# A change to a kernel

A Trainium2 kernel in raw Bass. Each change is traced through the code before it is run; then its result is given, and at the end why.

## The inputs

From the reference program:

~~~python
D_MODEL = 1024
BATCH = 1
SEQ = 512
DEPTH = 2
GLA_HEADS = 4
GLA_DK = 64
GLA_DV = 128
GLA_GATE_RANK = 16
GLA_GATE_TAU = 16.0
GLA_CHUNK = 64
ATT_HEADS = 8
ATT_HD = 64
DILATED_BRANCHES = ((128, 1), (512, 4), (2048, 16))
GLA_QK_W = GLA_HEADS * GLA_DK
GLA_V_W = GLA_HEADS * GLA_DV
ATT_W = ATT_HEADS * ATT_HD
AB_IN_W = 2 * GLA_QK_W + 2 * GLA_V_W + GLA_GATE_RANK + 3 * ATT_W
AB_OUT_W = GLA_V_W + ATT_W
D_RNN = 1024
RNN_BLOCKS = 8
RNN_BLOCK_W = D_RNN // RNN_BLOCKS
CONV_W = 4
LRU_C = 8.0
PEER_HEADS = 8
PEER_NKEYS = 128
PEER_EXPERTS = PEER_NKEYS * PEER_NKEYS
PEER_DQ = 256
PEER_TOPK = 16
PEER_BLOCK = 128
NORM_EPS = 1e-6
N_EVEN = (DEPTH + 1) // 2
N_ODD = DEPTH // 2
kernel_name = "hybrid_gla_dilated_rglru_peer"
_drawn_inputs = setup_inputs
def setup_inputs(seed: int = 0) -> dict:
    key = jax.random.key(seed)
    ks = jax.random.split(key, 24)
    nrm = jax.random.normal
    D = D_MODEL
    lru_u = jax.random.uniform(ks[14], (N_ODD, D_RNN), minval=0.9, maxval=0.999)
    lru_a = lru_u ** (1.0 / LRU_C)
    return {
        "x": nrm(ks[0], (BATCH, SEQ, D), jnp.float32),
        "mix_norm": 1.0 + 0.02 * nrm(ks[1], (DEPTH, D)),
        "ffn_norm": 1.0 + 0.02 * nrm(ks[2], (DEPTH, D)),
        "ab_w_in": nrm(ks[3], (N_EVEN, D, AB_IN_W)) * D ** -0.5,
        "gla_w_alpha": nrm(ks[4], (N_EVEN, GLA_GATE_RANK, GLA_QK_W)) * GLA_GATE_RANK ** -0.5,
        "gla_b_alpha": 0.1 * nrm(ks[5], (N_EVEN, GLA_QK_W)),
        "gla_head_gain": 1.0 + 0.02 * nrm(ks[6], (N_EVEN, GLA_V_W)),
        "ab_w_out": nrm(ks[7], (N_EVEN, AB_OUT_W, D)) * AB_OUT_W ** -0.5,
        "c_w_in": nrm(ks[8], (N_ODD, D, 2 * D_RNN)) * D ** -0.5,
        "c_conv_w": nrm(ks[9], (N_ODD, CONV_W, D_RNN)) * CONV_W ** -0.5,
        "c_conv_b": 0.02 * nrm(ks[10], (N_ODD, D_RNN)),
        "c_w_rgate": nrm(ks[11], (N_ODD, RNN_BLOCKS, RNN_BLOCK_W, RNN_BLOCK_W)) * RNN_BLOCK_W ** -0.5,
        "c_b_rgate": 0.02 * nrm(ks[12], (N_ODD, D_RNN)),
        "c_w_igate": nrm(ks[13], (N_ODD, RNN_BLOCKS, RNN_BLOCK_W, RNN_BLOCK_W)) * RNN_BLOCK_W ** -0.5,
        "c_b_igate": 0.02 * nrm(ks[15], (N_ODD, D_RNN)),
        "c_lambda": jnp.log(lru_a) - jnp.log1p(-lru_a),
        "c_w_out": nrm(ks[16], (N_ODD, D_RNN, D)) * D_RNN ** -0.5,
        "peer_w_query": nrm(ks[17], (DEPTH, D, PEER_HEADS * PEER_DQ)) * D ** -0.5,
        "peer_sub_keys": nrm(ks[18], (DEPTH, PEER_HEADS, 2, PEER_NKEYS, PEER_DQ // 2)) * (PEER_DQ // 2) ** -0.5,
        "peer_u": nrm(ks[19], (DEPTH, PEER_EXPERTS, D)) * D ** -0.5,
        "peer_v": nrm(ks[20], (DEPTH, PEER_EXPERTS, D)) * (PEER_HEADS * PEER_TOPK) ** -0.5,
        "final_norm": 1.0 + 0.02 * nrm(ks[21], (D,)),
    }
def setup_inputs(seed=0):
    import zlib
    import numpy as np
    out = dict(_drawn_inputs(seed))
    spreads = {}
    factors = {'ffn_norm': 6.536,
     'gla_b_alpha': 2.842,
     'gla_head_gain': 5.704,
     'c_b_rgate': 64.0,
     'c_b_igate': 39.407,
     'final_norm': 7.54}
    for name, (base, spread) in spreads.items():
        noise = np.random.default_rng([zlib.crc32(name.encode()), seed]).standard_normal(out[name].shape)
        drawn = base * np.exp(spread * noise) if base else spread * noise
        out[name] = __import__('jax').numpy.asarray(drawn.astype(out[name].dtype))
    for name, factor in factors.items():
        out[name] = (out[name] * factor).astype(out[name].dtype)
    return out
~~~

## The kernel

This version passes the check below. Parts that the changes do not touch are left out, as marked.

~~~python
import math
from contextlib import ExitStack
import numpy as np
import concourse.bass as bass
from concourse import mybir
F32 = mybir.dt.float32
I32 = mybir.dt.int32
U32 = mybir.dt.uint32
ALU = mybir.AluOpType
ACT = mybir.ActivationFunctionType
AX = mybir.AxisListType
P = 128
D = 1024
KD = D // P
T = 512
NT = T // P
EPS = 1e-6
BC = 256
GH, GDK, GDV, GRANK, GCHUNK = 4, 64, 128, 16, 64
# ... lines 20 to 27 left out
PH, PK, NKEYS = 8, 16, 128
HK = PH * PK
# ... lines 30 to 32 left out
TB = 32
# ... lines 34 to 39 left out
NCAND = _at
class Scope:
    def __init__(self, nc, name):
        self.nc, self.name, self.stack = nc, name, ExitStack()
# ... lines 44 to 48 left out
    def sb(self, name, shape, dt=F32):
        return self.stack.enter_context(self.nc.sbuf_tensor(f"{self.name}_{name}", shape, dt))
    def at(self, name, place, shape, dt=F32):
# ... lines 52 to 54 left out
    def sem(self, name):
        return self.nc.alloc_semaphore(f"{self.name}_{name}")
    def block(self):
        return self.stack.enter_context(self.nc.Block())
ROOM = 48312
BUFS = 7
QUADS = P // TB
SHARE = HK // QUADS
HALF = T // 2
class Room:
    def __init__(self, nc, s, words):
        self.s, self.words, self.next = s, words, 0
        self.base = nc.lookup_mloc(s.sb("room", [P, words])).addr
    def part(self, name, first, shape, dt=F32):
        assert first + math.prod(shape[1:]) <= self.words, (name, first, shape)
        return self.s.at(name, self.base + first * 4, shape, dt)
    def sb(self, name, shape, dt=F32):
        first = self.next
        self.next = first + -(-math.prod(shape[1:]) // 8) * 8
        return self.part(name, first, shape, dt)
# ... lines 75 to 84 stand in the diff
        at_pick = room.next
        self.pick = [room.sb(f"pick{k}", [P, PK, NCAND]) for k in range(2)]
        self.topf = room.part("topf", at_pick, [P, 4, PK])
        self.spare = room.part("cand_left", at_pick + PK * NCAND, [P, 2, NCAND])
        self.top = room.sb("top", [P, 2 * PH, PK])
        self.topi = room.sb("topi", [P, 2 * PH, PK], U32)
# ... lines 91 to 104 stand in the diff
        dve.wait_ge(self.chain, self.links)
        self.nc.vector.memset(self.tick[:], 0.0)
    def best_of(self, dve, lists):
        nc, low, high = self.nc, slice(0, 8), slice(8, 16)
        for values, _, best, _ in lists:
            last = nc.vector.max(best[:, low], values)
        self.link(dve, last)
        for values, copy, best, _ in lists:
            last = nc.vector.match_replace(copy, best[:, low], values, NEG)
        for values, copy, best, at in lists:
            last = nc.vector.max_index(at[:, low], best[:, low], values)
        self.link(dve, last)
        for _, copy, best, _ in lists:
            last = nc.vector.max(best[:, high], copy)
        self.link(dve, last)
        for _, copy, best, at in lists:
# ... lines 121 to 126 left out
    def candidates(self, dve, g):
        nc, halves = self.nc, slice(4 * g, 4 * g + 4)
        self.link(dve, nc.vector.tensor_copy(self.topf[:], self.topi[:, halves]))
        tf = self.topf[:].rearrange("p (h o) k -> p h o k", o=2)
        tv = self.top[:, halves].rearrange("p (h o) k -> p h o k", o=2)
        self.link(dve, nc.vector.tensor_scalar(tf[:, :, 0], tf[:, :, 0], float(NKEYS), None, ALU.mult))
        for src, dst in ((tv, self.cv), (tf, self.ci)):
            for a0, na, nb, at in CAND:
                out = dst[:, :, at:at + na * nb].rearrange("p h (a b) -> p h a b", a=na)
                one = src[:, :, 0, a0:a0 + na].unsqueeze(3).to_broadcast([P, 2, na, nb])
                two = src[:, :, 1, 0:nb].unsqueeze(2).to_broadcast([P, 2, na, nb])
                last = nc.vector.tensor_tensor(out, one, two, ALU.add)
        self.link(dve, last)
    def greatest(self, dve, g):
        self.best_of(dve, [(self.cv[:, k], self.spare[:, k], self.best[:, 2 * g + k], self.posi[:, k]) for k in range(2)])
        self.link(dve, self.nc.vector.tensor_copy(self.posf[:], self.posi[:]))
    def places(self, dve):
        at = self.at[:].unsqueeze(1).to_broadcast([P, PK, NCAND])
# ... lines 145 to 148 left out
    def picked(self, dve):
        for k in range(2):
            ids = self.ci[:, k].unsqueeze(1).to_broadcast([P, PK, NCAND])
            last = self.nc.vector.tensor_tensor(self.pick[k][:], self.pick[k][:], ids, ALU.mult)
# ... lines 153 to 166 stand in the diff
    def exponentials(self, act, p, g):
        act.wait_ge(self.diff, p * self.PAIRS + g + 1)
        heads = self.best[:, 2 * g:2 * g + 2]
        self.nc.scalar.activation(heads, heads, ACT.Exp).then_inc(self.exped, 1)
    def gates(self, dve, p, g):
        nc, heads = self.nc, slice(2 * g, 2 * g + 2)
# ... lines 173 to 187 stand in the diff
            self.greatest(dve, g)
        if at == self.STEPS[2]:
            self.places(dve)
        if at == self.STEPS[3]:
            self.picked(dve)
# ... lines 193 to 198 stand in the diff
        self.nc, self.choice, self.ps, self.resid, self.norms = nc, choice, bank, resid, norms
        self.rep = consts["rep"]
        self.uv, self.gain, self.ring = (A["uv0"], A["uv1"]), gain_rows, ring
        self.bufs = len(ring)
        self.hid = room.sb("hid", [P, SHARE])
        self.act_out = room.sb("act_out", [P, SHARE])
        self.lhs = room.sb("lhs", [P, self.bufs, TB])
        self.spread = room.sb("spread", [P, P])
        (self.gain_in, self.spreads, self.copied, self.x_there, self.dotted, self.gelued, self.placed, self.v_done, self.added) = (
# ... lines 208 to 224 stand in the diff
        act.wait_ge(self.norms.scaled, n + 1)
        if p:
            act.wait_ge(self.copied, 2 * (G - QUADS) + 2)
        self.nc.scalar.activation(self.spread[tokens], self.rep[tokens], ACT.Copy, scale=self.norms.rs[tokens, n, p % 2:p % 2 + 1]).then_inc(self.spreads, 1)
    def half(self, G, late):
        a = int(late == (G % 2 == 0))
        return a, 5 + G % 2 + a
    def copy_rows(self, pe, G, late):
        p, j = divmod(G, QUADS)
        (a, b), tokens = self.half(G, late), slice(TB * j, TB * j + TB)
# ... lines 235 to 240 stand in the diff
        dve.wait_ge(self.gain_in, 16 if p < NT else 48)
        dve.wait_ge(self.copied, 2 * G + late + 1)
        self.nc.vector.tensor_tensor(self.ps[:, b], self.ps[:, b], self.gain[p // NT][:, a * T:(a + 1) * T], ALU.mult).then_inc(self.x_there, 1)
    def dot(self, dve, p, k):
        n = p * HK + k
        G, r = divmod(n, SHARE)
        if r == 0:
            dve.wait_ge(self.x_there, 2 * G + 2)
        dve.wait_ge(self.landed[n % self.bufs], (n // self.bufs + 1) * 16)
        row = self.ring[n % self.bufs][:, 0:D].rearrange("p (a d) -> p a d", a=2)
        self.nc.vector.tensor_tensor_reduce(out=row, in0=row, in1=self.ps[:, 5 + G % 2:7 + G % 2], scale=1.0, scalar=0.0, op0=ALU.mult, op1=ALU.add,
                                            accum_out=self.hid[:, r:r + 1]).then_inc(self.dotted, 1)
    def activate(self, act, p, k):
# ... lines 254 to 269 stand in the diff
        tokens = slice(TB * j, TB * j + TB)
        dve.wait_ge(self.v_done, (G + 1) * SHARE)
        for a in range(QUADS):
            rows = self.resid[tokens, p % NT, a * BC:(a + 1) * BC]
            last = self.nc.vector.tensor_tensor(rows, self.ps[TB * a:TB * a + TB, 4, 0:BC], rows, ALU.add)
        last.then_inc(self.added, 1)
    def sum_rows(self, pe, p, k):
        n = p * HK + k
        G, r = divmod(n, SHARE)
        if r == 0 and G:
            pe.wait_ge(self.added, G)
        pe.wait_ge(self.placed, n + 1)
# ... lines 282 to 284 left out
        last.then_inc(self.v_done, 1)
class Weights:
    def __init__(self, nc, s, bufs, bank):
        self.nc, self.bufs, self.ps = nc, bufs, bank
        self.count = len(bufs)
        self.used, self.taken = s.sem("w_used"), s.sem("w_taken")
        self.loaded = [s.sem(f"w_loaded{k}") for k in range(self.count)]
    def load(self, sp, b, src):
        if b >= self.count:
            sp.wait_ge(self.used, b - self.count + 1)
        sp.dma_start(self.bufs[b % self.count], src).then_inc(self.loaded[b % self.count], 16)
    PIECES = 2 * KD
    def product(self, pe, b, xT, by_row, pieces=range(PIECES)):
        nc = self.nc
        w = self.bufs[b % self.count].rearrange("p (k c) -> p k c", k=KD)
        for n in pieces:
            a, d = divmod(n, KD)
            out, cols = self.ps[:, b % 2, a * HALF:(a + 1) * HALF], slice(a * P, (a + 1) * P)
            if n == 0:
                pe.wait_ge(self.loaded[b % self.count], 16 * (b // self.count + 1))
# ... lines 305 to 314 left out
class Norms:
    def __init__(self, nc, s, resid, gains, ident, bank):
        self.nc, self.resid, self.gains, self.ident, self.ps = nc, resid, gains, ident, bank
        self.ss, self.ms, self.root, self.rs = (s.sb(f"n_{x}", [P, 8, 2]) for x in ("ss", "ms", "root", "rs"))
        self.squared, self.mean, self.rooted, self.scaled, self.normed, self.turned, self.x_there = (
            s.sem(f"n_{x}") for x in ("squared", "mean", "rooted", "scaled", "normed", "turned", "x_there"))
    def squares(self, act, n, rows, t):
        c = 2 * (n // 2 % 2) + t
        self.nc.scalar.activation(rows[:, t], self.resid[:, c], ACT.Square, accum_out=self.ss[:, n, t:t + 1]).then_inc(self.squared, 1)
    def rows_scaled(self, act, n, rows):
        act.wait_ge(self.scaled, n + 1)
        for t in range(2):
            c = 2 * (n // 2 % 2) + t
            self.nc.scalar.activation(rows[:, t], self.resid[:, c], ACT.Copy, scale=self.rs[:, n, t:t + 1]).then_inc(self.normed, 1)
# ... lines 329 to 338 left out
    def mean_dve(self, dve, n):
        dve.wait_ge(self.squared, 2 * n + 2)
        self.nc.vector.tensor_scalar(self.ms[:, n], self.ss[:, n], 1.0 / D, EPS, ALU.mult, ALU.add).then_inc(self.mean, 1)
# ... lines 342 to 344 left out
    def turn(self, pe, n, rows):
        for t in range(2):
            pe.wait_ge(self.normed, n + t + 1)
            for d in range(KD):
                at = (d % 2) * HALF + t * P
# ... lines 350 to 352 left out
    def turn_sums(self, pe, n, i):
        if i >= 2:
            pe.wait_ge(self.x_there, KD * n + 2 * (i - 1))
        for d in (2 * i, 2 * i + 1):
            for t in range(2):
                at = (d % 2) * HALF + t * P
                last = self.nc.tensor.transpose(self.ps[:, 2 + i % 2, at:at + P], self.resid[:, 2 * (n // 2 % 2) + t, d * P:(d + 1) * P], self.ident[:])
        last.then_inc(self.turned, 1)
class Tail:
    def __init__(self, nc, s, A, layer, out_blocks, firsts, weights, norms, bank, resid, scores, keys, q, rows, xT, choice):
        self.nc, self.layer, self.firsts, self.w, self.norms, self.ps, self.resid = nc, layer, firsts, weights, norms, bank, resid
        self.out_blocks, self.query_blocks, self.keys_dram = out_blocks, A["w_query"][layer], A["keysT"][layer]
        self.scores, self.keys, self.q, self.rows, self.xT, self.choice = scores, keys, q, rows, xT, choice
        self.keys_in, self.s_done, self.s_taken = (s.sem(f"t{layer}_{x}") for x in ("keys_in", "s_done", "s_taken"))
# ... lines 367 to 382 left out
    def act_q(self, act, hf, i):
# ... lines 384 to 387 left out
        self.nc.scalar.activation(self.q[:, m % 2], self.w.result(b), ACT.Copy).then_inc(self.w.taken, 1)
    def act_scores(self, act, hf, i):
        m = hf * PH + i
        act.wait_ge(self.s_done, m + 1)
        if i == 0 and self.layer:
            act.wait_ge(self.choice.chosen, (2 * hf + 2) * self.choice.PAIRS)
# ... lines 394 to 400 left out
    def out_dve(self, dve, hf, i):
# ... lines 402 to 404 left out
        self.nc.vector.tensor_tensor(out, self.w.result(b), out, ALU.add).then_inc(self.w.taken, 1)
    def rank_dve(self, dve, hf, i):
        dve.wait_ge(self.s_taken, hf * PH + i + 1)
        self.choice.head(dve, 2 * hf, i)
# ... lines 409 to 416 left out
    def pe_query(self, pe, hf, i):
        if i == 0:
            pe.wait_ge(self.norms.x_there, KD * (self.n(hf) + 1))
        self.w.product(pe, self.firsts[hf] + 4 + i, self.xT, False)
        if i:
            self.pe_scores(pe, hf, i - 1)
    def pe_query_piece(self, pe, hf, x):
        i, n = divmod(x, self.w.PIECES)
        if x == 0:
            pe.wait_ge(self.norms.x_there, KD * (self.n(hf) + 1))
        self.w.product(pe, self.firsts[hf] + 4 + i, self.xT, False, (n,))
        if n == 7 and i:
            self.pe_scores(pe, hf, i - 1)
    def pe_scores(self, pe, hf, i):
# ... lines 431 to 436 left out
        for t in range(2):
            for o in range(2):
                at = (2 * t + o) * NKEYS
# ... lines 440 to 442 left out
class First:
# ... lines 444 to 449 left out
    def __init__(self, nc, s, A, weights, norms, bank, resid, ident, place, own, rows):
        self.nc, self.A, self.w, self.norms, self.ps, self.resid, self.ident = nc, A, weights, norms, bank, resid, ident
# ... lines 452 to 469 left out
        self.rows = own("rows", 0, [P, 2, D])
# ... lines 471 to 478 left out
        self.mx, self.nb, self.den, self.rden = (s.sb(f"att_{x}", [P, 2 * 2 * AH]) for x in ("mx", "nb", "den", "rden"))
# ... lines 480 to 488 left out
        self.links = 0
    CONSTS = 16 * 6
    def link(self, dve, ins):
        self.links += 1
        ins.then_inc(self.chain, 1)
        dve.wait_ge(self.chain, self.links)
    def sp_constants(self, sp):
        A = self.A
        for dst, src in ((self.scan_mask[:], A["scan_mask"].partition_broadcast(P)), (self.causal[:], A["causal"]), (self.w_alpha[:], A["w_alpha"]),
                         (self.head_gain[:], A["head_gain"].partition_broadcast(P)), (self.w_rank[:], A["w_glr"]), (self.b_alpha[:], A["b_alpha"])):
# ... lines 499 to 539 left out
    def gla_turn_pe(self, pe, g):
# ... lines 541 to 543 left out
        for m in range(GPAIRS):
            for t in range(2):
                at = (m * 2 + t) * P
                last = self.nc.tensor.transpose(self.ps[:, self.T_BANK[g], at:at + P], self.ke[g][:, m, t * P:(t + 1) * P], self.ident[:])
        last.then_inc(self.k_turned, 1)
    def gla_kv_pe(self, pe, g):
        pe.wait_ge(self.rows_there, g + 1)
        pe.wait_ge(self.w.taken, self.until(g, 9))
        for c in range(4 - g):
            r, t = slice(GCHUNK * (c % 2), GCHUNK * (c % 2) + GCHUNK), c // 2
            for h in range(GH):
                m, hh = h // 2, h % 2
                at = m * HALF + t * GDV
# ... lines 557 to 614 left out
    def mix_turn_pe(self, pe, g):
        pe.wait_ge(self.av_taken, (g + 1) * 2 * AH)
        pe.wait_ge(self.gla_done, g + 1)
        for d in range(KD):
            for t in range(2):
                at = (d % 2) * HALF + t * P
# ... lines 621 to 625 left out
    def in_act(self, act, g, i):
# ... lines 627 to 629 left out
        heads, cols = slice(2 * (kind // 3), 2 * (kind // 3) + 2), slice((kind % 2) * HALF, (kind % 2 + 1) * HALF)
# ... lines 631 to 727 left out
    def gla_states_dve(self, dve, g):
# ... lines 729 to 731 left out
        for c in range(chunks):
            for m in range(GPAIRS):
                at = m * HALF + c // 2 * GDV
# ... lines 735 to 785 left out
class Recurrent:
    IN = 2 * RT // 2
    FIRST = (48, 68)
    def __init__(self, nc, s, A, weights, norms, tail, bank, xT, xb, gb, xc, ig, av, rows, wr, wi, experts):
        self.nc, self.A, self.w, self.norms, self.tail, self.ps, self.xT, self.xb, self.gb, self.xc = nc, A, weights, norms, tail, bank, xT, xb, gb, xc
        self.ig, self.av, self.rg, self.rows, self.wr, self.wi, self.experts = ig, av, gb, rows, wr, wi, experts
        self.cw, self.vec, self.sp8 = s.sb("conv_w", [P, RT, CONV]), s.sb("vec", [P, 4, RT]), s.sb("sp8", [P, 8, RT])
        self.hc = s.sb("h_carry", [P, RT])
        self.hx = s.sb("h_first", [P, RT])
        self.mid = bank[:, 2:4].rearrange("p b (a t) -> p (b a) t", a=2)
        (self.loaded, self.chain, self.conved, self.carried, self.g_done, self.gated, self.exps, self.lam_abs, self.lam_exp, self.sp_there,
         self.q_there, self.q_rooted, self.y_there, self.a_squared, self.bent, self.mid_read) = (s.sem(f"rec_{x}") for x in (
             "loaded", "chain", "conved", "carried", "g_done", "gated", "exps", "lam_abs", "lam_exp", "sp_there", "q_there", "q_rooted", "y_there",
             "a_squared", "bent", "mid_read"))
        self.links = 0
    LOADED = 7 * 16
    def link(self, dve, ins):
        self.links += 1
        ins.then_inc(self.chain, 1)
        dve.wait_ge(self.chain, self.links)
    def sp_constants(self, sp):
        A = self.A
        for dst, src in ((self.wr[:], A["w_rgate"]), (self.wi[:], A["w_igate"]), (self.cw[:], A["conv_w"]),
                         (self.vec[:, 0], A["conv_b"]), (self.vec[:, 1], A["b_rgate"]), (self.vec[:, 2], A["b_igate"]),
                         (self.vec[:, 3], A["lam"])):
# ... lines 811 to 825 left out
    def act_x(self, act, hf, i):
# ... lines 827 to 830 left out
        self.nc.scalar.activation(self.xb[:, 2 * i:2 * i + 2, CONV - 1:], self.w.result(b), ACT.Copy).then_inc(self.w.taken, 1)
# ... lines 832 to 837 left out
    def gate_act(self, act, hf, g):
# ... lines 839 to 841 left out
        nc.scalar.activation(self.ig[hf][:, g], self.ps[:, 2 + g % 2, HALF:], ACT.Sigmoid, bias=self.vec[:, 2, g:g + 1]).then_inc(self.gated, 1)
    def decays_act(self, act, hf):
        nc = self.nc
        act.wait_ge(self.sp_there, 1)
        act.wait_ge(self.gated, (hf + 1) * RT)
# ... lines 847 to 862 left out
    def conv_dve(self, dve, hf, h, k):
        nc, x, cw, M = self.nc, self.xb, self.cw, RT // 2
        last = CONV - 1
# ... lines 866 to 873 left out
        for g in range(M * h, M * h + M):
# ... lines 875 to 879 left out
            else:
                nc.vector.scalar_tensor_tensor(self.xc[:, g], tap, part, mid, ALU.mult, ALU.add).then_inc(self.conved, 1)
# ... lines 882 to 886 left out
    def bend_dve(self, dve, hf, h):
# ... lines 888 to 892 left out
        nc.vector.scalar_tensor_tensor(q, q, 1.0, self.mid, ALU.add, ALU.mult).then_inc(self.q_there, 1)
# ... lines 894 to 944 left out
    def gates_pe(self, pe, hf, g):
# ... lines 946 to 948 left out
        if g >= 2:
            pe.wait_ge(self.gated, hf * RT + g - 1)
# ... lines 951 to 954 left out
class Final:
    def __init__(self, nc, s, resid, out, rows, gain, experts):
        self.nc, self.resid, self.rows, self.gain, self.experts = nc, resid, rows, gain, experts
        self.out = out.rearrange("(t p) d -> p t d", p=P)
        self.ss, self.ms, self.root, self.rs = (s.sb(f"f_{x}", [P, NT]) for x in ("ss", "ms", "root", "rs"))
        self.squared, self.mean, self.rooted, self.scaled, self.there, self.stored = (s.sem(f"f_{x}") for x in (
            "squared", "mean", "rooted", "scaled", "there", "stored"))
    def sp(self, sp):
        for c in range(NT):
            sp.wait_ge(self.there, c + 1)
            sp.dma_start(self.out[:, c], self.rows[:, c]).then_inc(self.stored, 16)
        sp.wait_ge(self.stored, NT * 16)
    def squares_act(self, act, c):
        act.wait_ge(self.experts.added, QUADS * (NT + c + 1))
        self.nc.scalar.activation(self.rows[:, c], self.resid[:, c], ACT.Square, accum_out=self.ss[:, c:c + 1]).then_inc(self.squared, 1)
# ... lines 970 to 972 left out
    def mean_dve(self, dve, c):
        dve.wait_ge(self.squared, c + 1)
        self.nc.vector.tensor_scalar(self.ms[:, c:c + 1], self.ss[:, c:c + 1], 1.0 / D, EPS, ALU.mult, ALU.add).then_inc(self.mean, 1)
    def dve(self, dve, c):
        nc = self.nc
        dve.wait_ge(self.rooted, c + 1)
        nc.vector.reciprocal(self.rs[:, c:c + 1], self.root[:, c:c + 1]).then_inc(self.scaled, 1)
# ... lines 980 to 988 stand in the diff
def pair_at(q, g):
    return SECOND[g] if q == 1 else LATER[q % 2][g]
def head_at(q, i):
# ... lines 992 to 996 left out
def trunk(nc, A, out):
    with Scope(nc, "main") as s:
# ... lines 999 to 1001 left out
        iota = s.sb("iota", [P, P])
        bank = s.ps("bank", [P, 8, T])
        room = Room(nc, s, ROOM)
        part = room.part
        scores = part("scores", 0, [P, NT, 2 * PH, NKEYS])
        place = lambda name, at, shape, dt=F32: part(name, 8192 + at, shape, dt)
        own = lambda name, at, shape: [part(f"{name}{k}", 4096 * k + at, shape) for k in range(2)]
# ... lines 1009 to 1015 stand in the diff
        ring = room.sb("ring", [P, BUFS, 2 * D])
        mix0 = First(nc, s, A, weights, norms, bank, resid, ident, place, own, ring[:, 0].rearrange("p (t d) -> p t d", t=2))
        keys = place("keys", 12800, [P, 2 * PH * NKEYS])
        tail0 = Tail(nc, s, A, 0, A["w_out0"], (12, 36), weights, norms, bank, resid, scores, keys, place("q0", 4096, [P, 2, 2, HALF]),
# ... lines 1020 to 1027 left out
        experts = Experts(nc, s, choice, A, consts, bank, resid, norms, gain_rows, [ring[:, k] for k in range(BUFS)], room)
# ... lines 1029 to 1031 left out
        loaded = [s.sem(f"loaded{k}") for k in range(2)]
# ... lines 1033 to 1035 left out
        def _(sp):
            x = A["x"].rearrange("(t p) d -> p t d", p=P)
            sp.dma_start(resid[:, 0:2], x[:, 0:2]).then_inc(loaded[0], 16)
            sp.dma_start(ident[:], A["ident"]).then_inc(loaded[0], 16)
            sp.dma_start(gains[:], A["gains"]).then_inc(loaded[0], 16)
            for i in range(2):
                mix0.sp_in(sp, 0, i)
            mix0.sp_constants(sp)
            sp.dma_start(resid[:, 2:4], x[:, 2:4]).then_inc(loaded[1], 16)
            sp.dma_start(iota[:], A["iota"].partition_broadcast(P)).then_inc(loaded[1], 16)
            sp.dma_start(consts["rep"][:], A["rep"]).then_inc(loaded[1], 16)
            tail0.sp_keys(sp)
            sp.dma_start(gain_rows[0], A["ffn_rows"][0].partition_broadcast(P)).then_inc(experts.gain_in, 16)
            for g in range(2):
                heads = 0
                for i in range(2 - 2 * g, mix0.IN):
                    mix0.sp_in(sp, g, i)
                    while heads < (2 * (i == mix0.IN - 1) if g else mix0.BIASES[i]):
# ... lines 1054 to 1062 left out
            sp.wait_ge(tail0.s_done, 2 * PH)
            mix1.sp_constants(sp)
            tail1.sp_keys(sp)
            sp.dma_start(gain_rows[1], A["ffn_rows"][1].partition_broadcast(P)).then_inc(experts.gain_in, 16)
            sp.dma_start(gain_rows[2], A["final_norm"].partition_broadcast(P)).then_inc(experts.gain_in, 16)
            for hf in range(2):
                for i in range(mix1.IN):
                    mix1.sp_in(sp, hf, i)
                for i in range(4):
                    tail1.sp_out(sp, hf, i)
                tail1.sp_query(sp, hf)
# ... lines 1074 to 1079 stand in the diff
            act.wait_ge(loaded[0], 48)
            for t in range(2):
                norms.squares(act, 0, mix0.rows[0], t)
            norms.root_mean(act, 0)
# ... lines 1084 to 1103 left out
            mix0.gla_root_act(act, 0)
            mix0.mix_turn_act(act, 0)
            for i in range(4):
                tail0.act_gains(act, 0, i)
            tail0.act_squares(act, 0)
            norms.root_mean(act, 1)
            act.wait_ge(loaded[1], 48)
            for t in range(2):
                norms.squares(act, 2, mix0.rows[1], t)
            norms.root_mean(act, 2)
            norms.rows_scaled(act, 2, mix0.rows[1])
            experts.spread_scale(act, 0)
            for i in range(5):
                tail0.act_q(act, 0, i)
                if i:
# ... lines 1119 to 1125 stand in the diff
                    experts.activate(act, p, k)
                    G, r = divmod(p * HK + k, SHARE)
                    if r == 10 and G + 1 < 2 * NT * QUADS:
                        experts.spread_scale(act, G + 1)
# ... lines 1130 to 1138 stand in the diff
                            tail0.act_scores(act, 0, (1, 3, 7, 12).index(k) + 4)
                        if k in (14, 15):
                            for d in range(4 * (k - 14), 4 * (k - 13)):
# ... lines 1142 to 1212 left out
        def _(dve):
# ... lines 1214 to 1216 left out
            dve.wait_ge(mix0.consts, mix0.CONSTS)
# ... lines 1218 to 1228 left out
            mix0.gla_gated_dve(dve, 0)
            mix0.gla_out_dve(dve, 0)
            for i in range(4):
                tail0.out_dve(dve, 0, i)
            for n in (1, 2):
                norms.mean_dve(dve, n)
                norms.scale_dve(dve, n)
            dve.wait_ge(loaded[1], 48)
            choice.positions()
            for i in range(4):
# ... lines 1239 to 1251 stand in the diff
                hf, q = 0 if p < NT else 1, p + 1
# ... lines 1253 to 1266 stand in the diff
                            if k == head_at(q, i):
                                if q % 2:
                                    choice.head(dve, q % NT, i)
                                else:
# ... lines 1271 to 1294 stand in the diff
                            mix0.gla_scan_dve(dve, 1)
                        if k == IN_AT + 27:
                            mix0.gla_keys_dve(dve, 1)
# ... lines 1298 to 1339 left out
                            mix1.y_dve(dve, hf)
                    if p == 2 * NT - 1:
                        if k in (12, 22, 32):
# ... lines 1343 to 1349 stand in the diff
        @block.tensor
        def _(pe):
            pe.wait_ge(loaded[0], 48)
# ... lines 1353 to 1371 left out
            mix0.out_wait_pe(pe, 0)
            for i in range(4):
                tail0.pe_out(pe, 0, i, mix0.mixT[0])
# ... lines 1375 to 1385 stand in the diff
                    G, r = divmod(p * HK + k, SHARE)
# ... lines 1387 to 1395 stand in the diff
                        if k == 10:
                            tail0.pe_scores(pe, 0, PH - 1)
                        if k == 12:
                            pe.wait_ge(tail0.s_taken, PH)
                            pe.wait_ge(weights.taken, tail0.firsts[0] + 12)
# ... lines 1401 to 1423 left out
                    if p in tails:
                        tail, half = tails[p]
                        if k == 4 and p > 1:
                            pe.wait_ge(mix1.y_there, half + 1)
                            pe.wait_ge(mix1.gated, (half + 1) * RT)
# ... lines 1429 to 1448 left out
def kernel(**inputs):
# ... lines 1450 to 1468 left out
    with np.errstate(divide="ignore"):
# ... lines 1470 to 1472 left out
    causal = np.tile(((j <= i) & (j // GCHUNK == i // GCHUNK)).astype(np.int32), (1, GH))
    arrays = {
        "x": x["x"].reshape(T, D),
        "gains": np.stack([columns(x[n][k]) for n in ("mix_norm", "ffn_norm") for k in range(2)], axis=1),
        "ident": np.eye(P, dtype=np.float32),
        "iota": np.arange(P, dtype=np.float32),
        "rep": np.tile(np.eye(TB, dtype=np.float32), (QUADS, QUADS)),
        "scan_mask": (np.arange(HALF) % GCHUNK != 0).astype(np.float32),
        "causal": causal,
        "att_bias": att_bias.transpose(1, 0, 2),
        "w_glr": w_in[:, at_glr:at_glr + GRANK].reshape(KD, P, GRANK).transpose(1, 0, 2),
        "w_ab": blocks(w_in, [at_aq, at_ak, at_av, at_aq + BC, at_ak + BC, at_av + BC, 0, qk, at_gv, at_gv + BC, at_gg, at_gg + BC]),
# ... lines 1485 to 1505 left out
    feed, A = {}, {}
    for name, a in arrays.items():
        feed[f"in_{name}"] = np.ascontiguousarray(a)
        A[name] = nc.dram_tensor(f"in_{name}", a.shape, mybir.dt.from_np(a.dtype), kind="ExternalInput").ap()
# ... lines 1510 to 1513 left out
~~~

## The check

Each version is built for the chip and then run in the instruction-level simulator with its race detector on. The run must end, and the outputs must be finite and agree with the reference within bounds. A version can fail by a data race, a semaphore race, a deadlock, NaN or inf, wrong values, a read of memory that it has not written, or a refusal by the build. The simulator fills memory that was never written with NaN and refuses most reads of bytes that still belong to an earlier tile.

## Change 1, to the kernel above

~~~diff
--- before.py
+++ after.py
@@ -75,10 +75,8 @@
 class Choice:
     PAIRS = PH // 2
     EACH = 2 * PK // QUADS
-    def slots(self, g, j):
-        return slice(SHARE * j + self.EACH * g, SHARE * j + self.EACH * (g + 1))
-    def __init__(self, nc, s, consts, scores, room):
-        self.nc, self.iota, self.scores = nc, consts["iota"], scores
+    def __init__(self, nc, s, consts, scores, bank, room):
+        self.nc, self.iota, self.rep, self.scores, self.ps = nc, consts["iota"], consts["rep"], scores, bank
         self.work = room.sb("work", [P, 2, NKEYS])
         self.cv, self.ci = (room.sb(f"cand_{x}", [P, 2, NCAND]) for x in ("sum", "id"))
         self.at = room.sb("cand_at", [P, NCAND])
@@ -91,14 +89,14 @@
         self.best = room.sb("best", [P, PH, PK])
         self.posi = room.sb("posi", [P, 2, PK], U32)
         self.posf = room.sb("posf", [P, 2, PK])
-        self.idf = room.sb("idf", [P, 2 * PK])
+        self.pair = room.sb("pair", [P, 2, 2 * PK])
         self.idi = room.sb("idi", [P, 2, HK], I32)
         self.gate = room.sb("gate", [P, 2, HK])
         self.den = room.sb("den", [P, PH])
         self.tick = room.sb("tick", [P, 1])
-        self.links = 0
-        self.chain, self.diff, self.exped, self.chosen, self.gated = (
-            s.sem(f"choice_{x}") for x in ("chain", "diff", "exped", "chosen", "gated"))
+        self.links, self.spread = 0, 0
+        self.chain, self.diff, self.exped, self.numbered, self.shared, self.copied, self.chosen, self.gated = (
+            s.sem(f"choice_{x}") for x in ("chain", "diff", "exped", "numbered", "shared", "copied", "chosen", "gated"))
     def link(self, dve, ins):
         self.links += 1
         ins.then_inc(self.chain, 1)
@@ -153,14 +151,12 @@
         self.link(dve, last)
     def numbers(self, dve, p, g):
         nc = self.nc
+        if p or g:
+            dve.wait_ge(self.copied, 2 * (p * self.PAIRS + g) - 1)
         for k in range(2):
-            last = nc.vector.tensor_reduce(self.idf[:, k * PK:(k + 1) * PK], self.pick[k][:], AX.X, ALU.add)
-        self.link(dve, last)
+            last = nc.vector.tensor_reduce(self.pair[:, 0, k * PK:(k + 1) * PK], self.pick[k][:], AX.X, ALU.add)
+        last.then_inc(self.numbered, 1)
         heads = slice(2 * g, 2 * g + 2)
-        for e in range(QUADS):
-            for j in range(QUADS):
-                last = nc.vector.tensor_copy(self.idi[TB * e:TB * e + TB, p % 2, self.slots(g, j)], self.idf[TB * j:TB * j + TB, self.EACH * e:self.EACH * e + self.EACH])
-        last.then_inc(self.chosen, 1)
         first = self.best[:, heads, 0:1].to_broadcast([P, 2, PK - 1])
         self.link(dve, nc.vector.tensor_tensor(self.best[:, heads, 1:], self.best[:, heads, 1:], first, ALU.subtract))
         nc.vector.memset(self.best[:, heads, 0:1], 0.0).then_inc(self.diff, 1)
@@ -173,15 +169,45 @@
         dve.wait_ge(self.exped, p * self.PAIRS + g + 1)
         self.link(dve, nc.vector.tensor_reduce(self.den[:, heads], self.best[:, heads], AX.X, ALU.add))
         self.link(dve, nc.vector.reciprocal(self.den[:, heads], self.den[:, heads]))
+        if p or g:
+            dve.wait_ge(self.copied, 2 * (p * self.PAIRS + g))
+        nc.vector.tensor_tensor(self.pair[:, 1].rearrange("p (h k) -> p h k", h=2), self.best[:, heads],
+                                self.den[:, heads].unsqueeze(2).to_broadcast([P, 2, PK]), ALU.mult).then_inc(self.shared, 1)
+    def third(self, G):
+        return 7 - 2 * (G % 2)
+    def copy_pair(self, pe, p, g, which, G, dotted):
+        x = p * self.PAIRS + g
+        pe.wait_ge(self.shared if which else self.numbered, x + 1)
+        if which:
+            pe.wait_ge(self.chosen, x + 1)
+        else:
+            if x:
+                pe.wait_ge(self.gated, x)
+            if G:
+                pe.wait_ge(dotted, SHARE * G)
+        for j in range(QUADS):
+            at, tokens = (which * QUADS + j) * TB, slice(TB * j, TB * j + TB)
+            last = self.nc.tensor.matmul(self.ps[:, self.third(G), at:at + TB], self.rep[tokens], self.pair[tokens, which], start=True, stop=True)
+        last.then_inc(self.copied, 1)
+        self.spread = x + 1
+    def quarter(self, e, p, g, which, G, into):
+        rows, each = slice(TB * e, TB * e + TB), self.EACH
+        return (into[rows, p % 2].rearrange("p (j r) -> p j r", j=QUADS)[:, :, each * g:each * (g + 1)],
+                self.ps[rows, self.third(G), which * P:(which + 1) * P].rearrange("p (j x) -> p j x", j=QUADS)[:, :, each * e:each * (e + 1)])
+    def take_numbers(self, dve, p, g, G):
+        dve.wait_ge(self.copied, 2 * (p * self.PAIRS + g) + 1)
         for e in range(QUADS):
-            h, at = 2 * g + e * self.EACH // PK, e * self.EACH % PK
-            for j in range(QUADS):
-                tokens = slice(TB * j, TB * j + TB)
-                last = nc.vector.tensor_scalar(self.gate[TB * e:TB * e + TB, p % 2, self.slots(g, j)], self.best[tokens, h, at:at + self.EACH],
-                                               self.den[tokens, h:h + 1], None, ALU.mult)
+            out, src = self.quarter(e, p, g, 0, G, self.idi)
+            last = self.nc.vector.tensor_copy(out, src)
+        last.then_inc(self.chosen, 1)
+    def take_gates(self, act, p, g, G):
+        act.wait_ge(self.copied, 2 * (p * self.PAIRS + g) + 2)
+        for e in range(QUADS):
+            out, src = self.quarter(e, p, g, 1, G, self.gate)
+            last = self.nc.scalar.activation(out, src, ACT.Copy)
         last.then_inc(self.gated, 1)
-    STEPS = (6, 8, 10, 12, 14, 18)
-    def step(self, dve, p, g, at):
+    STEPS = (6, 8, 10, 12, 14, 17, 18)
+    def step(self, dve, p, g, at, G):
         if at == self.STEPS[0]:
             self.candidates(dve, g)
         if at == self.STEPS[1]:
@@ -193,6 +219,8 @@
         if at == self.STEPS[4]:
             self.numbers(dve, p, g)
         if at == self.STEPS[5]:
+            self.take_numbers(dve, p, g, G)
+        if at == self.STEPS[6]:
             self.gates(dve, p, g)
 class Experts:
     def __init__(self, nc, s, choice, A, consts, bank, resid, norms, gain_rows, ring, room):
@@ -208,17 +236,21 @@
             s.sem(f"e_{x}") for x in ("gain_in", "spreads", "copied", "x_there", "dotted", "gelued", "placed", "v_done", "added"))
         self.landed = [s.sem(f"landed{k}") for k in range(self.bufs)]
     def pool(self, pool):
-        nc = self.nc
-        for p in range(2 * NT):
-            for k in range(HK):
-                n = p * HK + k
-                if k < SHARE and k % self.choice.EACH == 0:
-                    pool.wait_ge(self.choice.chosen, p * self.choice.PAIRS + k // self.choice.EACH + 1)
-                if n >= self.bufs:
-                    pool.wait_ge(self.v_done, n - self.bufs + 1)
-                nc.gpsimd.indirect_dma_start(self.ring[n % self.bufs], None, self.uv[p // NT],
-                                             bass.IndirectOffsetOnAxis(self.choice.idi[:, p % 2, k:k + 1], 0)).then_inc(
-                                                 self.landed[n % self.bufs], 16)
+        last = 2 * NT * HK
+        for n in range(self.bufs - 1):
+            self.gather(pool, n)
+        for n in range(last):
+            self.place(pool, n)
+            if n + self.bufs - 1 < last:
+                self.gather(pool, n + self.bufs - 1)
+    def gather(self, pool, n):
+        p, k = divmod(n, HK)
+        if k < SHARE and k % self.choice.EACH == 0:
+            pool.wait_ge(self.choice.chosen, p * self.choice.PAIRS + k // self.choice.EACH + 1)
+        if n >= self.bufs:
+            pool.wait_ge(self.v_done, n - self.bufs + 1)
+        self.nc.gpsimd.indirect_dma_start(self.ring[n % self.bufs], None, self.uv[p // NT],
+                                          bass.IndirectOffsetOnAxis(self.choice.idi[:, p % 2, k:k + 1], 0)).then_inc(self.landed[n % self.bufs], 16)
     def spread_scale(self, act, G):
         p, j = divmod(G, QUADS)
         n, tokens = p // 2 * 2 + 1, slice(TB * j, TB * j + TB)
@@ -235,6 +267,8 @@
         pe.wait_ge(self.spreads, G + 1)
         if G >= (1 if late else 2):
             pe.wait_ge(self.dotted, SHARE * (G if late else G - 1))
+        if not late and self.choice.spread:
+            pe.wait_ge(self.choice.gated, self.choice.spread)
         self.nc.tensor.matmul(self.ps[:, b], self.spread[tokens], self.resid[tokens, p % NT, a * T:(a + 1) * T], start=True, stop=True).then_inc(self.copied, 1)
     def gain_rows(self, dve, G, late):
         p, (a, b) = G // QUADS, self.half(G, late)
@@ -254,16 +288,18 @@
         n = p * HK + k
         r = n % SHARE
         act.wait_ge(self.dotted, n + 1)
+        if n >= SHARE:
+            act.wait_ge(self.placed, n - SHARE + 1)
         self.nc.scalar.activation(self.act_out[:, r:r + 1], self.hid[:, r:r + 1], ACT.Gelu_apprx_tanh).then_inc(self.gelued, 1)
-    def place(self, dve, p, k):
-        n = p * HK + k
+    def place(self, pool, n):
+        p, k = divmod(n, HK)
         r = n % SHARE
-        dve.wait_ge(self.gelued, n + 1)
+        pool.wait_ge(self.gelued, n + 1)
         if k < SHARE and k % self.choice.EACH == 0:
-            dve.wait_ge(self.choice.gated, p * self.choice.PAIRS + k // self.choice.EACH + 1)
+            pool.wait_ge(self.choice.gated, p * self.choice.PAIRS + k // self.choice.EACH + 1)
         if n >= self.bufs:
-            dve.wait_ge(self.v_done, n - self.bufs + 1)
-        self.nc.vector.tensor_scalar(self.lhs[:, n % self.bufs], self.rep[:, 0:TB], self.act_out[:, r:r + 1],
+            pool.wait_ge(self.v_done, n - self.bufs + 1)
+        self.nc.gpsimd.tensor_scalar(self.lhs[:, n % self.bufs], self.rep[:, 0:TB], self.act_out[:, r:r + 1],
                                      self.choice.gate[:, p % 2, k:k + 1], ALU.mult, ALU.mult).then_inc(self.placed, 1)
     def add(self, dve, G):
         p, j = divmod(G, QUADS)
@@ -980,9 +1016,9 @@
         dve.wait_ge(self.scaled, c + 1)
         nc.vector.scalar_tensor_tensor(self.rows[:, c], self.resid[:, c], self.rs[:, c:c + 1], self.gain, ALU.mult,
                                        ALU.mult).then_inc(self.there, 1)
-LATER = (47, 60, 78, 98), (16, 58, 72, 106)
+LATER = (50, 61, 82, 98), (18, 50, 66, 98)
 HEADS = (45, 51, 58, 64, 76, 82, 96, 102)
-SECOND = (24, 52, 90, 106)
+SECOND = (24, 50, 82, 98)
 IN_AT = 17
 ATT_AT = IN_AT + 64
 PACE = 3
@@ -1009,7 +1045,7 @@
         room.next = 8192 + 16520
         wbuf = room.sb("w_block", [P, 2, KD * BC])
         consts = {"iota": iota, "rep": room.sb("rep", [P, P])}
-        choice = Choice(nc, s, consts, scores, room)
+        choice = Choice(nc, s, consts, scores, bank, room)
         gain0 = room.sb("gain0", [P, D])
         weights = Weights(nc, s, [wbuf[:, k] for k in range(2)], bank)
         norms = Norms(nc, s, resid, gains, ident, bank)
@@ -1074,6 +1110,7 @@
             final.sp(sp)
         @block.gpsimd
         def _(pool):
+            pool.wait_ge(loaded[1], 48)
             experts.pool(pool)
         @block.scalar
         def _(act):
@@ -1119,7 +1156,7 @@
                     tail0.act_scores(act, 0, i - 1)
                 if i == 3:
                     choice.exponentials(act, 0, 0)
-            choice.exponentials(act, 0, 1)
+            choice.take_gates(act, 0, 0, 0)
             for p in range(2 * NT):
                 hf, q = 0 if p < NT else 1, p + 1
                 for k in range(HK):
@@ -1130,9 +1167,13 @@
                     for g in range(choice.PAIRS):
                         if q < 2 * NT and k == pair_at(q, g) + 16:
                             choice.exponentials(act, q, g)
+                        if q < 2 * NT and k == pair_at(q, g) + 21:
+                            choice.take_gates(act, q, g, G)
                     if p == 0:
-                        if k in (11, 19):
-                            choice.exponentials(act, 0, 2 + k // 19)
+                        if k in (3, 11, 19):
+                            choice.exponentials(act, 0, 1 + k // 8)
+                        if k in (6, 14, 22):
+                            choice.take_gates(act, 0, 1 + k // 8, G)
                         if k in (0, 5, 9):
                             tail0.act_q(act, 0, 5 + k // 4)
                         if k in (1, 3, 7, 12):
@@ -1239,13 +1280,13 @@
                 tail0.rank_dve(dve, 0, i)
                 if i == 2:
                     choice.gates(dve, 0, 0)
-                if i % 2:
-                    choice.candidates(dve, i // 2)
-                    choice.greatest(dve, i // 2)
+                if i == 1:
+                    choice.candidates(dve, 0)
+                    choice.greatest(dve, 0)
                     choice.places(dve)
                     choice.picked(dve)
-                    choice.numbers(dve, 0, i // 2)
-                if i == 1:
+                    choice.numbers(dve, 0, 0)
+                    choice.take_numbers(dve, 0, 0, 0)
                     experts.gain_rows(dve, 0, False)
                     experts.gain_rows(dve, 0, True)
             for p in range(2 * NT):
@@ -1253,14 +1294,11 @@
                 for k in range(HK):
                     G, r = divmod(p * HK + k, SHARE)
                     if G and r == 0:
-                        experts.place(dve, (G - 1) // QUADS, (k - 1) % HK)
                         experts.gain_rows(dve, G, True)
                     experts.dot(dve, p, k)
-                    if G and r == 1:
+                    if G and r == 2:
                         experts.add(dve, G - 1)
-                    if r:
-                        experts.place(dve, p, k - 1)
-                    if r == 22 and G + 1 < 2 * NT * QUADS:
+                    if r == 28 and G + 1 < 2 * NT * QUADS:
                         experts.gain_rows(dve, G + 1, False)
                     if q < 2 * NT:
                         for i in range(PH):
@@ -1271,24 +1309,24 @@
                                     tail, half = tails[q - 1]
                                     tail.rank_dve(dve, half, i)
                         for g in range(choice.PAIRS):
-                            choice.step(dve, q, g, k - pair_at(q, g))
+                            choice.step(dve, q, g, k - pair_at(q, g), G)
                     if p == 0:
-                        if k == 1:
-                            choice.gates(dve, 0, 1)
-                        if k in (2, 4, 8, 13):
-                            tail0.rank_dve(dve, 0, (2, 4, 8, 13).index(k) + 4)
-                        if k in (5, 14):
-                            choice.candidates(dve, 2 + k // 14)
-                        if k in (6, 15):
-                            choice.greatest(dve, 2 + k // 15)
-                        if k in (7, 16):
+                        if k in (4, 5, 11, 13):
+                            tail0.rank_dve(dve, 0, (4, 5, 11, 13).index(k) + 4)
+                        if k in (0, 6, 14):
+                            choice.candidates(dve, 1 + k // 6)
+                        if k in (0, 7, 15):
+                            choice.greatest(dve, 1 + k // 7)
+                        if k in (1, 8, 16):
                             choice.places(dve)
-                        if k in (9, 17):
+                        if k in (1, 9, 17):
                             choice.picked(dve)
-                        if k in (10, 18):
-                            choice.numbers(dve, 0, 2 + k // 18)
-                        if k in (13, 21):
-                            choice.gates(dve, 0, 2 + k // 21)
+                        if k in (2, 10, 18):
+                            choice.numbers(dve, 0, 1 + k // 9)
+                        if k in (3, 11, 19):
+                            choice.take_numbers(dve, 0, 1 + k // 8, G)
+                        if k in (4, 12, 20):
+                            choice.gates(dve, 0, 1 + k // 8)
                         if k == IN_AT + 16:
                             mix0.gla_z_dve(dve, 1)
                         if k == IN_AT + 20:
@@ -1343,7 +1381,6 @@
                             final.mean_dve(dve, k // 10 - 1)
                         if k in (17, 27, 37):
                             final.dve(dve, k // 10 - 1)
-            experts.place(dve, 2 * NT - 1, HK - 1)
             experts.add(dve, 2 * NT * QUADS - 1)
             final.mean_dve(dve, NT - 1)
             final.dve(dve, NT - 1)
@@ -1375,11 +1412,13 @@
                 if i:
                     tail0.pe_turn(pe, 0, i - 1)
             tail0.pe_turn(pe, 0, 3)
-            for i in range(6):
-                tail0.pe_query(pe, 0, i)
-                if i == 1:
+            for x in range(6 * weights.PIECES):
+                tail0.pe_query_piece(pe, 0, x)
+                if x == 34:
                     experts.copy_rows(pe, 0, False)
                     experts.copy_rows(pe, 0, True)
+                if x in (56, 76):
+                    choice.copy_pair(pe, 0, 0, x // 76, 0, experts.dotted)
             for p in range(2 * NT):
                 hf = 0 if p < NT else 1
                 for k in range(HK):
@@ -1387,9 +1426,16 @@
                     if r == SHARE - 1 and G + 1 < 2 * NT * QUADS:
                         experts.copy_rows(pe, G + 1, True)
                     experts.sum_rows(pe, p, k)
-                    if r == 16 and G + 1 < 2 * NT * QUADS:
+                    if r == 24 and G + 1 < 2 * NT * QUADS:
                         experts.copy_rows(pe, G + 1, False)
+                    for g in range(choice.PAIRS):
+                        if p + 1 < 2 * NT and k - pair_at(p + 1, g) in (15, 19):
+                            choice.copy_pair(pe, p + 1, g, (k - pair_at(p + 1, g)) // 19, G, experts.dotted)
                     if p == 0:
+                        if k in (2, 10, 18):
+                            choice.copy_pair(pe, 0, 1 + k // 9, 0, G, experts.dotted)
+                        if k in (4, 13, 21):
+                            choice.copy_pair(pe, 0, 1 + k // 9, 1, G, experts.dotted)
                         if k < 8:
                             for x in range(4 * k, 4 * k + 4):
                                 tail0.pe_query_piece(pe, 0, 6 * weights.PIECES + x)
~~~

### Trace

1. Hunks in order.
- `Choice` gains `bank`, `rep`, `pair` ([P,2,32], replacing `idf` [P,32]) and the semaphores `numbered`, `shared`, `copied`.
- `numbers` writes `pair[:,0]` and `gates` writes `pair[:,1]`. `copy_pair` multiplies them into bank `third(G)`. `take_numbers` (DVE) and `take_gates` (ACT) evacuate to `idi` and `gate`. `STEPS` gets a seventh entry.
- `pool` now interleaves `place` and `gather`; `place` moves from DVE to GpSimd.
- `copy_rows` waits on `gated`; `activate` waits on `placed`.
- `LATER` and `SECOND` shift. The engine loops are retimed, and the first query products are issued by piece.

2. Is the index map kept? `rep[tokens]` is four 32x32 identities side by side, so output row 32e+t, column 32j+x holds `pair[32j+t, which, x]`. `quarter` sends columns 8e..8e+7 of each j to slots 32j+8g..+7 in rows 32e. The removed code sent `idf[TB*j.., 8e..]` to `SHARE*j + EACH*g`. For gates the flat x=8e is head 2g+8e//16, place 8e%16, as before. Each output is one product by 1.0 plus zeros, so ids up to 16383 survive in fp32. The map is identical.

3. Is `third(G)` free? `half` gives banks 5,6 for even G and 6,7 for odd G. `third` is 7 for even and 5 for odd, the bank G does not dot from. Group G-1 did use it, and `pe.wait_ge(dotted, SHARE * G)` covers that. Group G+1 takes it back at r=24 through `copy_rows(.., False)`: G=0 gives G+1=1, a=1, bank 7. The line `pe.wait_ge(self.choice.gated, self.choice.spread)` holds that write until ACT has read.

4. Do all uses fall in one group before r=24? `which` 0 at +15 and 1 at +19:
- `LATER[0]`: 65/69, 76/80, 97/101, 113/117.
- `LATER[1]`: 33/37, 65/69, 81/85, 113/117.
- `SECOND`: 39/43, 65/69, 97/101, 113/117.

Residues mod 32 run from 1 to 21. `take_numbers` at +17 ends at r=19 and `take_gates` at +21 ends at r=23, always in the same G. In pass 0 the copies are at k=2..21 and gates are taken by k=22. Every engine computes the same bank.

5. Can two engines meet in the bank? PE numbers copy, `copied` 2x+1; DVE reads, `chosen` x+1; the PE gate copy waits for `chosen` x+1; ACT waits for `copied` 2x+2, then `gated` x+1; the next numbers copy waits for `gated` x+1. Accesses by PE, DVE and ACT therefore alternate.

6. Can the four matmuls inside `copy_pair` meet one another? Each contracts 32 rows beginning at 32j, so they are four row tiles, and all write 128 partitions of one bank with no wait between. The Trainium skill's PSUM page says different row tiles cannot write one bank at once, and measured a collision for it in one bank and quadrant. Their columns are disjoint and each has `start=True, stop=True`, so no sum is lost to cleared bits. The TensorE page says matmuls start and end in program order but overlap across row tiles. On silicon this is a real exposure. Whether the simulator's detector models two TensorE row tiles is not printed. Existing `copy_rows` issues one row tile per bank at a time and so does not settle it. This stays open.

7. Are `pair` rewrites ordered? `numbers` waits for `copied` 2x-1, which is the previous numbers copy; `gates` waits for 2x, the previous gate copy. PE issues 0 then 1 for every x (65, 69, then 76, 80), so the counts name those copies. The removed link after the reduces is followed by the linked subtract before `topf` is rewritten; DVE is FIFO.

8. Pool start. `gather` 0..5 need `chosen` 1. Then `place(0)` needs `gelued` 1 and `gated` 1, after which come `gather(6)`, `place(1)` and so on. `rep` is guarded by `pool.wait_ge(loaded[1], 48)`. The new GpSimd `tensor_scalar` touches only SBUF: `rep`, `act_out`, `gate`, `lhs`, all fp32. Legal.

9. Deadlock, preamble. PE at x=56 waits for `numbered` 1. DVE reaches it after rank 1, needing `s_taken` 2, which ACT gives after query 2 (x=47) and scores 1 (x=39). PE at x=76 waits for `shared` 1. That needs rank 2, hence `act_q` 3 (x=63), scores 2 (x=55), and the exponentials ACT runs at i=3. All precede x=76.

10. Deadlock, pass 0. `place(2)` precedes `gather(8)`, which waits for `chosen` 2. DVE gives it at k=3, after PE copies at k=2, whose `sum_rows` needs only `placed` 3. The same holds for `gather(16)` after `place(10)` and `gather(24)` after `place(18)`. `place(8)` needs `gated` 2: DVE gates at k=4 after ACT's exponentials at k=3, PE at k=4, ACT at k=6. Pair 2: PE 10, DVE 11 and 12, PE 13, ACT 14. Pair 3: PE 18, DVE 19 and 20, PE 21, ACT 22, and `copy_rows` at 24 wants 4. Ranks 4 and 5 at k=4,5 precede candidates at 6; ranks 6 and 7 at 11,13 precede 14. No cycle.

11. Middle and last passes. For q=2, g=0: numbers at 64, PE at 65, take at 67, gates at 68, PE at 69, ACT at 71, each one step behind its producer. The gather for the next pass's k=0 is issued after `place` k=122; the last `chosen` comes at 115. In the last pass q=8, so no pair runs; the final `place` is issued in the Pool loop.

12. Removed DVE waits. `dot(n)` rewrites `hid[:, r]` last read by `activate(n-32)`. It waits for `landed` n, whose gather waited for `v_done` n-6, which implies `placed` and `gelued` through n-7. Closed. `act_out` is closed by `act.wait_ge(self.placed, n - SHARE + 1)`. `gate[q%2]` is rewritten no earlier than k=39, after `placed` p*128+8, past every read of pass p-1. `idi` gathers of that pass have landed.

13. Reordered pairs. Candidates for g at +6 must follow the earlier pair's numbers at +14: 50+14=64 against 61+6=67, and 18+14=32 against 56. `HEADS` 45,51 / 58,64 / 76,82 / 96,102 precede 56, 67, 88, 104. The odd-q times are in `head_at`, whose lines are left out.

14. Space. The printed growth is 32 words in `room`. The total depends on `NCAND`, whose definition is left out, so it cannot be formed.

15. Weighing. Protocol, counts and mapping close. The riskiest new access is the write into `third(G)`, closed against other engines by the `chosen`/`gated` waits and against the next group by the wait in `copy_rows`. Four row tiles in one bank is the remaining doubt and would show as B. A passing run is the likelier forecast, held with moderate confidence.

Verdict before the run: it passes the check (chance of passing: 64 in 100).

### Result

The version failed with a data race.

~~~text
PsumBankConflict: PSUM bank conflict (core 0): PE WRITE(main_bank) and the earlier PE WRITE(main_bank) both use PSUM bank 7, partitions 0-31, and nothing orders them: the earlier instruction is PE instruction #502 and engine PE is only synchronized with PE instructions through #488. PSUM collision: two Tensor Engine matmuls from different row tiles (stationary operands at SBUF partitions 0 and 32, tiling mode 32x128) write the same PSUM bank quadrant (partitions 0-127 and 0-127) without ordering. The PE array runs different row tiles of one tiling mode concurrently; on trn2 this is NRT error 1004 (PSUM_COLLISION) at 4 or more fp32 columns per matmul and silently wrong sums at 1-2 columns.
Prior Instruction I-19103 :  PE Matmult wait:S[main_choice_numbered]>=1 out=[dt.float32@main_bank_set+3584:[[4096, 128], [1, 32]]] in=[dt.float32@main_pair_65_set:[[64, 32], [1, 32]], dt.float32@main_rep_51_set:[[128, 32], [1, 128]]] start_tensor_calc=True stop_tensor_calc=True tile_size=(32, 128) tile_position=(0, 0) 
Current Instruction I-19104 :  PE Matmult out=[dt.float32@main_bank_set+3616:[[4096, 128], [1, 32]]] in=[dt.float32@main_pair_65_set+2048:[[64, 32], [1, 32]], dt.float32@main_rep_51_set+4096:[[128, 32], [1, 128]]] start_tensor_calc=True stop_tensor_calc=True tile_size=(32, 128) tile_position=(32, 0) 
~~~

## Trying a fix

Step 6 of the trace found this. The message's instructions, at partitions 0 and 32 and at `main_bank` offsets 3584 and 3616, are the j=0 and j=1 matmuls of the first `copy_pair`. This repair orders all four row tiles through their completions, so `copied` is counted per matmul.

~~~diff
--- before.py
+++ after.py
@@ -153,5 +153,5 @@
         nc = self.nc
         if p or g:
-            dve.wait_ge(self.copied, 2 * (p * self.PAIRS + g) - 1)
+            dve.wait_ge(self.copied, QUADS * (2 * (p * self.PAIRS + g) - 1))
         for k in range(2):
             last = nc.vector.tensor_reduce(self.pair[:, 0, k * PK:(k + 1) * PK], self.pick[k][:], AX.X, ALU.add)
@@ -171,5 +171,5 @@
         self.link(dve, nc.vector.reciprocal(self.den[:, heads], self.den[:, heads]))
         if p or g:
-            dve.wait_ge(self.copied, 2 * (p * self.PAIRS + g))
+            dve.wait_ge(self.copied, QUADS * 2 * (p * self.PAIRS + g))
         nc.vector.tensor_tensor(self.pair[:, 1].rearrange("p (h k) -> p h k", h=2), self.best[:, heads],
                                 self.den[:, heads].unsqueeze(2).to_broadcast([P, 2, PK]), ALU.mult).then_inc(self.shared, 1)
@@ -188,6 +188,7 @@
         for j in range(QUADS):
             at, tokens = (which * QUADS + j) * TB, slice(TB * j, TB * j + TB)
-            last = self.nc.tensor.matmul(self.ps[:, self.third(G), at:at + TB], self.rep[tokens], self.pair[tokens, which], start=True, stop=True)
-        last.then_inc(self.copied, 1)
+            if j:
+                pe.wait_ge(self.copied, QUADS * (2 * x + which) + j)
+            self.nc.tensor.matmul(self.ps[:, self.third(G), at:at + TB], self.rep[tokens], self.pair[tokens, which], start=True, stop=True).then_inc(self.copied, 1)
         self.spread = x + 1
     def quarter(self, e, p, g, which, G, into):
@@ -196,5 +197,5 @@
                 self.ps[rows, self.third(G), which * P:(which + 1) * P].rearrange("p (j x) -> p j x", j=QUADS)[:, :, each * e:each * (e + 1)])
     def take_numbers(self, dve, p, g, G):
-        dve.wait_ge(self.copied, 2 * (p * self.PAIRS + g) + 1)
+        dve.wait_ge(self.copied, QUADS * (2 * (p * self.PAIRS + g) + 1))
         for e in range(QUADS):
             out, src = self.quarter(e, p, g, 0, G, self.idi)
@@ -202,5 +203,5 @@
         last.then_inc(self.chosen, 1)
     def take_gates(self, act, p, g, G):
-        act.wait_ge(self.copied, 2 * (p * self.PAIRS + g) + 2)
+        act.wait_ge(self.copied, QUADS * (2 * (p * self.PAIRS + g) + 2))
         for e in range(QUADS):
             out, src = self.quarter(e, p, g, 1, G, self.gate)
~~~

Each later row tile now waits for the completion of the one before it, and the four readers wait for the matching multiples of `QUADS`. The final count is 256, and no semaphore or memory is added. The new waits name only earlier PE work, so they close no cycle. The remaining risk is a second fault in the moved Pool work or the retimed loops, which the first stop hid; a pass is likelier. Chance of passing: 80 in 100.

The patched version passed the check.

The run confirms that ordering the four matmuls clears the message, and it showed no second fault; the patched version was not run on a chip. It cures the fault and keeps the change, giving up the overlap of the four row tiles in `copy_pair`. The forecast's "the four readers" is wrong: `numbers` and `gates` wait in order to rewrite `pair`, and only `take_numbers` and `take_gates` read the bank.

## Why change 1 failed

The deciding rule stands on the Trainium skill's PSUM page: different row tiles may not write one bank and quadrant together. Disjoint columns do not help.

A chip would be harmed: the page gives error 1004 at 4 or more fp32 columns, and each matmul here writes 32. In the kernel before the change, DVE `tensor_copy` and `tensor_scalar` instructions did this spreading, so no row tiles took part.

The trace in hindsight. Step 6 found the pair and the rule, then left it: "Whether the simulator's detector models two TensorE row tiles is not printed", "This stays open". Step 15 turned that doubt into a pass. The check as printed has a race detector and counts a data race as a failure. With no wait between the writes in the printed loop, the pair was unordered on every run and should have decided the forecast.

Step 6's remark that matmuls start and end in program order does not lessen the fault, since row tiles still overlap, as that step itself says. Step 5 orders PE against DVE and ACT, but not the matmuls inside one `copy_pair` against each other.

The bank, residue and wait counts of steps 3, 4, 11 and 12 hold on a recount. Only the phrase "each one step behind its producer" in step 11 is false: by that step's own numbers DVE takes at 67 what PE copied at 65, and ACT takes at 71 what PE copied at 69. Those two gaps are two steps, which does no harm. The patched version keeps those banks and times, counts `copied` per matmul, and passed.

To carry over. When a change adds matmuls that contract different 32-partition slices, check whether two of them write the same PSUM bank and quadrant with no wait between; disjoint columns and program order on the Tensor engine do not make that safe.
